# A change to a kernel

A Trainium2 kernel in raw Bass. Each change is traced through the code before it is run; then its result is given, and at the end why.

## The inputs

From the reference program:

~~~python
D_MODEL = 1024
BATCH = 1
SEQ = 512
DEPTH = 1
CTX_LEN = 256
GRID_W = 64
FOURIER_W = 512
FOURIER_GROUPS = 8
RWKV_W = D_MODEL - FOURIER_W
HEAD = 64
N_HEADS = RWKV_W // HEAD
N_DIR = 2
DECAY_RANK = 64
ICLR_RANK = 64
GATE_RANK = 128
D_FF = 2816
RWKV_PROJ_W = 3 * RWKV_W + N_DIR * DECAY_RANK + N_DIR * ICLR_RANK + GATE_RANK
PROJ_W = FOURIER_W + RWKV_PROJ_W
NORM_EPS = 1e-6
GN_EPS = 64e-5
KK_EPS = 1e-12
N_HEADS_2 = 8
HEAD_DIM = 64
D_ATT = N_HEADS_2 * HEAD_DIM
WIN_ROWS_MAX = 8
WIN_COLS = 16
D_CONV = 512
CONV_WIDTH = 31
N_GROUPS = 4
EXPERTS_PER_GROUP = 8
N_EXPERTS = N_GROUPS * EXPERTS_PER_GROUP
TOP_K_IN_GROUP = 2
D_EXPERT = 512
MOE_BLOCK = 128
NEG_INF = -1e30
Q0 = 0
K0 = Q0 + D_ATT
V0 = K0 + D_ATT
GLU0 = V0 + D_ATT
GA0 = GLU0 + 2 * D_CONV
GB0 = GA0 + D_MODEL
D_IN = GB0 + D_MODEL
_drawn_inputs = setup_inputs
def setup_inputs(seed=0):
    out = dict(first_inputs(seed))
    for name, value in second_inputs(seed + 1).items():
        if name != "x":
            out[name + "_2"] = value
    return out
def setup_inputs(seed=0):
    import zlib
    import numpy as np
    out = dict(_drawn_inputs(seed))
    spreads = {}
    factors = {'ctx': 3.136,
     'c_ctx': 5.579,
     'norm1_g': 2.714,
     'norm2_g': 3.098,
     'decay_w2': 8.0,
     'iclr_a2': 5.759,
     'k_k': 8.0,
     'k_a': 5.389,
     'gn_g': 8.0,
     'gn_b': 8.0,
     'fourier_g': 4.579,
     'ffn_conv_b': 6.745,
     'ctx_2': 3.907,
     'b_mod_2': 6.845,
     'norm_mix_2': 8.0,
     'rpb_2': 8.0,
     'conv_b_2': 8.0,
     'conv_ln_g_2': 8.0,
     'conv_ln_b_2': 8.0,
     'norm_ffn_2': 4.977,
     'b_router_group_2': 8.0,
     'b_router_expert_2': 8.0,
     'final_norm_2': 2.832}
    for name, (base, spread) in spreads.items():
        noise = np.random.default_rng([zlib.crc32(name.encode()), seed]).standard_normal(out[name].shape)
        drawn = base * np.exp(spread * noise) if base else spread * noise
        out[name] = jnp.asarray(drawn.astype(out[name].dtype))
    for name, factor in factors.items():
        out[name] = (out[name] * factor).astype(out[name].dtype)
    return out
~~~

## The kernel

This version passes the check below. Parts that the changes do not touch are left out, as marked.

~~~python
import collections
import itertools
import numpy as np
import concourse.bass as bass
import concourse.mybir as mybir
from concourse.alu_op_type import AluOpType as ALU
ACT = mybir.ActivationFunctionType
F32 = mybir.dt.float32
I32 = mybir.dt.int32
U32 = mybir.dt.uint32
AX = mybir.AxisListType.X
ADD, SUB, MUL, MAX = ALU.add, ALU.subtract, ALU.mult, ALU.max
P = 128
D, KD = 1024, 8
SEQ, CTX = 512, 256
ALL = CTX + SEQ
GRID_W, ROWS = 64, SEQ // 64
# ... lines 18 to 20 left out
N_CTX, N_CHUNK = CTX // CHUNK, ALL // CHUNK
D_FF = 2816
KF = D_FF // P
# ... lines 24 to 35 left out
RING, SLOT = 4, 2048
MOD_FIRST = [0, 4, 1, 5, 2, 6, 3, 7]
FIRST_ORDER = [*range(8, 16), *range(4, 8), 16, 17, 18]
BLOCK, SPAN = 16, 32
WINDOW, BIAS_OF = (0, 8, 24, 32), (0, 1, 1, 2)
def columns(fields):
    at, out = 0, {}
# ... lines 43 to 81 left out
    for t2 in range(2):
# ... lines 83 to 89 left out
        of, at = p[:, None] % BLOCK + (0, 16, 48)[y], np.arange(SPAN)[None] + (0, 8, 32)[y]
# ... lines 91 to 107 left out
    half = SEQ // 2 + 1
# ... lines 109 to 118 left out
    q, row, col = np.arange(P)[:, None, None, None], np.arange(ROWS)[None, None, :, None], np.arange(SPAN)[None, None, None, :]
    first = np.array((0, -8, -16))[None, :, None, None]
# ... lines 121 to 141 left out
    bias = np.concatenate([one["b_router_group_2"][0], one["b_router_expert_2"][0]])
# ... lines 143 to 146 left out
        both = np.stack([one[a][0], one[b]])
# ... lines 148 to 151 left out
    w_up = one["ffn_w_up"][0]
    up = np.stack([w_up[:, :D_FF].reshape(D, KF, P), w_up[:, D_FF:].reshape(D, KF, P)], 2)
# ... lines 154 to 160 left out
        "w_up": tiled(np.ascontiguousarray(up.reshape(D, 2 * D_FF)), 256),
# ... lines 162 to 178 left out
        self.psum = nc.alloc_psum_tensor("psum", [P, 4096], F32)
        self.bank = [self.psum[:, 512 * i:512 * i + 512] for i in range(8)]
        self.vec = self.mem[:, 0:N_COL]
        self.const = self.mem[:, N_COL:N_COL + N_CONST]
        at = N_COL + N_CONST
        self.mod = [self.mem[:, at + 96 * b:at + 96 * b + 96].rearrange("p (m t) -> p m t", t=2) for b in range(2)]
# ... lines 185 to 187 left out
        self.silu = [self.mem[:, at + 16 * b:at + 16 * b + 16] for b in range(2)]
# ... lines 189 to 195 left out
        self.freed = {}
        self.stream = []
        self.place = {}
# ... lines 199 to 201 left out
    def sem(self, name):
        s = self.named.pop(name, None) or self.nc.alloc_semaphore(name)
        self.live.append(s)
        return s
# ... lines 206 to 209 left out
        self.freed = {g: [] for g in self.freed}
    def v(self, name, i=0, n=1):
        return self.vec[:, COL[name] + i:COL[name] + i + n]
    def c(self, name, i=0, n=128):
        return self.const[:, CAT[name] + i:CAT[name] + i + n]
    def at(self, words, n):
        assert self.free_at + words + n <= 53100, (self.free_at + words + n)
        return self.mem[:, self.free_at + words:self.free_at + words + n]
    def slot(self, g, n=SLOT):
        a = self.ring_at + (g % RING) * SLOT
        return self.mem[:, a:a + n]
    def weights_ready(self, pe, g):
        pe.wait_ge(self.w_loaded[g % RING], 16 * (g // RING + 1))
    def put(self, name, tile, use=""):
        self.place[name + use, tile] = len(self.stream)
        self.stream.append(self.d[name][tile])
    def number(self, name, tile):
        return self.place[name, tile]
    def frees(self, numbers, sem, per=1):
        for i, g in enumerate(numbers):
            self.freed[g] = [(sem, per * (i + 1))]
# ... lines 231 to 233 left out
    def send_weights(self, sp, upto=None):
# ... lines 235 to 248 left out
    for kt in range(KD):
# ... lines 250 to 263 left out
        last = pe.matmul(bank[g:g + 32, :], k.c("pick", 31 - j // 4, 32), x, start=j < 4, stop=j >= len(pieces) - 4, skip_group_check=True)
# ... lines 265 to 267 left out
        last = pe.matmul(bank[:, at + 16 * q:at + 16 * q + 8], rows[:, P * q:P * q + P], k.c("by_piece", 0, 8),
                         start=True, stop=True, skip_group_check=True)
    return last
def mod_add_bias(k, dve, bank, at, b, m0, t, n, added, value):
    four = lambda x: x.rearrange("p (j q) -> p j q", q=4)
    mod = k.mod[b][:, :, t]
    sums = bank[:, at:at + 64].rearrange("p (q j) -> p j q", q=4)[:, 0:n]
    bias = k.v(("ada_b", "b_mod")[b], m0, 4 * n)
# ... lines 276 to 286 left out
    def __init__(self, k, name, src, dst, parts, gain, shift, after=None):
        self.src, self.dst, self.parts, self.gain, self.shift, self.after = src, dst, parts, gain, shift, after
        self.done = k.sem(name + "_applied")
# ... lines 290 to 294 left out
        for kt in range(KD):
# ... lines 296 to 298 left out
    def ready(self, pe, kt, i):
        pe.wait_ge(self.done, len(self.parts) * kt + i + 1)
# ... lines 301 to 305 left out
    at = work + KD * ALL
# ... lines 307 to 311 left out
    landed = [k.sem(f"start_x{i}") for i in range(4)]
# ... lines 313 to 319 left out
    mod = k.mod[0]
# ... lines 321 to 341 left out
        for kt in range(KD):
# ... lines 343 to 392 left out
        for kt in range(KD):
# ... lines 394 to 425 left out
                dve.tensor_tensor(halves, halves, spread, MUL).then_inc(s["normal"], 1)
# ... lines 427 to 439 left out
    def __init__(self, k, name, work, stat, spread, tiles=KD, second=None, stat2=None):
# ... lines 441 to 451 left out
        ins = act.activation(halved(out) if len(src.shape) == 3 else out, src, ACT.Square)
# ... lines 453 to 457 left out
        for n, bank in enumerate((self.stat, self.stat2) if self.second else (self.stat,)):
# ... lines 459 to 487 left out
    acc, rows = mod_places
# ... lines 489 to 781 left out
                    dve.tensor_tensor(prods[ct], K[:, 0, ct, CTX:ALL], in_time(1, K[:, 1, ct, CTX:ALL]), ADD).then_inc(s["both"], 1)
# ... lines 783 to 811 left out
        last = eng.tensor_tensor(x[:, 0:j, j:32], x[:, 0:j, j:32], part, ADD).then_inc(step, 1)
# ... lines 813 to 819 left out
    N = ring(0, 4096).rearrange("p (n q c) -> p n q c", n=8, q=8)
# ... lines 821 to 824 left out
    S, tmp_p = pair(work[:, 10240:10752], 8), work[:, 10752:11008]
# ... lines 826 to 848 left out
    both = [(q, h) for q in range(8) for h in range(2)]
# ... lines 850 to 865 left out
    half = lambda i, x: k.psum[:, 512 + 1024 * i:1536 + 1024 * i].rearrange("p (g x t) -> p g x t", g=8, x=2)[:, :, x]
# ... lines 867 to 958 left out
        def lower(c, bank, pieces=both):
# ... lines 960 to 1065 left out
        ready = lambda n: both[2 * 4 * (n % 2) + 2 * (n // 2):2 * 4 * (n % 2) + 2 * (n // 2) + 2]
# ... lines 1067 to 1347 left out
    def __init__(self, k, name, per, tiles_of, rhs, gate, x, dst, banks=(0, 1, 2, 3), norm=None):
        self.k, self.per, self.tiles_of, self.rhs, self.gate, self.x, self.dst = k, per, tiles_of, rhs, gate, x, dst
        self.banks, self.norm = [k.bank[b] for b in banks], norm
        self.summed, self.done = k.sem(name + "_summed"), k.sem(name + "_done")
# ... lines 1352 to 1373 left out
    N, COLS = KF // 2, SEQ // 2
# ... lines 1375 to 1377 left out
        self.k, self.gate, self.x = k, gate, x
        wide = lambda at: k.at(at, n * c).rearrange("p (k t) -> p k t", k=n)
        narrow = lambda at: k.at(at, n * P).rearrange("p (k m) -> p k m", k=n)
        self.b11, self.b12, self.b21, self.b22 = rhs[:, 0:n, 0:c], rhs[:, 0:n, c:2 * c], rhs[:, n:2 * n, 0:c], rhs[:, n:2 * n, c:2 * c]
        self.t1, self.t2, self.t3, self.t4 = wide(t_at), wide(t_at + n * c), self.b12, wide(t4_at)
        self.s1, self.s2, self.s4 = (narrow(s_at + n * P * i) for i in range(3))
        self.p1, self.p2, self.p3, self.p4, self.p5, self.p6, self.p7 = before.p1, before.p2, before.p3, before.p4, before.p5, before.p6, before.p7
        self.s1_made, self.s2_made, self.s3_made, self.s4_made, self.t_made = (
            before.s1_made, before.s2_made, before.s3_made, before.s4_made, before.t_made)
# ... lines 1387 to 1396 left out
    def weights(self, p, i):
        return self.k.slot(self.tile(p, i), self.N * P).rearrange("p (k m) -> p k m", k=self.N)
    def bank(self, b):
        return self.k.bank[b][:, 0:self.COLS]
    def landed(self, eng, p, *tiles):
        for i in tiles:
            self.k.weights_ready(eng, self.tile(p, i))
# ... lines 1404 to 1414 left out
    def make_s3(self, dve, p):
        dve.tensor_tensor(self.weights(p, 2), self.weights(p, 0), self.weights(p, 2), SUB).then_inc(self.s3_made, 1)
# ... lines 1417 to 1422 left out
    def make_t1(self, dve):
        dve.tensor_tensor(self.t1, self.b12, self.b11, SUB).then_inc(self.t_made, 1)
    def make_t2(self, dve):
        dve.wait_ge(self.t_made, self.old + 1)
        dve.tensor_tensor(self.t2, self.b22, self.t1, SUB).then_inc(self.t_made, 1)
    def make_t3(self, dve):
        dve.tensor_tensor(self.t3, self.b22, self.b12, SUB).then_inc(self.t_made, 1)
    def make_t4(self, dve):
        dve.wait_ge(self.t_made, self.old + 3)
        dve.tensor_tensor(self.t4, self.b21, self.t2, SUB).then_inc(self.t_made, 1)
    def product(self, pe, bank, w, rhs, first, last, done):
        for i in range(self.N):
            ins = pe.matmul(self.bank(bank), w[:, i], rhs[:, i], start=first and i == 0, stop=last and i == self.N - 1, skip_group_check=True)
        ins.then_inc(done, 1)
# ... lines 1437 to 1472 left out
    def add(self, dve, p, row, half, bank, done):
        m = 2 * p + row
        x = self.x[:, m, self.COLS * half:self.COLS * half + self.COLS]
        dve.scalar_tensor_tensor(out=x, in0=self.bank(bank), scalar=self.gate(m), in1=x, op0=MUL, op1=ADD).then_inc(done, 1)
# ... lines 1477 to 1510 left out
class SevenSquare:
    N, COLS, PAIRS = KD // 2, SEQ // 2, KD // 2
    def __init__(self, k, name, rhs, gate, x, dst, banks, s_places, t_places, v_kept):
        n, c = self.N, self.COLS
        self.k, self.name, self.gate, self.x, self.dst = k, name, gate, x, dst
        self.X, self.V, self.Z, self.W = banks
        self.b11, self.b12, self.b21, self.b22 = rhs
        self.s1, self.s2, self.s4 = ([s.rearrange("p (k m) -> p k m", k=n) for s in places] for places in s_places)
        self.t1, self.t2, self.t4 = t_places
        self.t3, self.kept, self.v_kept = self.b12, v_kept, k.sem(name + "_v_kept")
        self.p1, self.p2, self.p3, self.p4, self.p5, self.p6, self.p7 = (k.sem(f"seven_product_{i}") for i in range(1, 8))
        self.s1_made, self.s2_made, self.s3_made, self.s4_made, self.t_made = (k.sem("seven_" + x) for x in ("s1", "s2", "s3", "s4", "t"))
# ... lines 1523 to 1529 left out
    def landed(self, eng, p):
        self.k.weights_ready(eng, self.k.number(self.name, p))
    def make_s1(self, dve, p):
        self.landed(dve, p)
        dve.tensor_tensor(self.s1[p], self.quarter(p, 1, 0), self.quarter(p, 1, 1), ADD).then_inc(self.s1_made, 1)
    def make_s2(self, dve, p):
        dve.wait_ge(self.s1_made, p + 1)
        dve.tensor_tensor(self.s2[p], self.s1[p], self.quarter(p, 0, 0), SUB).then_inc(self.s2_made, 1)
    def make_s3(self, dve, p):
        dve.wait_ge(self.s1_made, p + 1)
        dve.tensor_tensor(self.quarter(p, 1, 0), self.quarter(p, 0, 0), self.quarter(p, 1, 0), SUB).then_inc(self.s3_made, 1)
    def make_s4(self, dve, p):
        dve.wait_ge(self.s2_made, p + 1)
        dve.tensor_tensor(self.s4[p], self.quarter(p, 0, 1), self.s2[p], SUB).then_inc(self.s4_made, 1)
    def make_t1(self, dve):
        dve.tensor_tensor(self.t1, self.b12, self.b11, SUB).then_inc(self.t_made, 1)
    def make_t2(self, dve):
        dve.wait_ge(self.t_made, 1)
        dve.tensor_tensor(self.t2, self.b22, self.t1, SUB).then_inc(self.t_made, 1)
    def make_t3(self, dve):
        dve.wait_ge(self.t_made, 1)
        dve.tensor_tensor(self.t3, self.b22, self.b12, SUB).then_inc(self.t_made, 1)
    def make_t4(self, dve):
        dve.wait_ge(self.t_made, 2)
        dve.tensor_tensor(self.t4, self.b21, self.t2, SUB).then_inc(self.t_made, 1)
    def product(self, pe, bank, w, rhs, first, last, done):
        for i in range(self.N):
            ins = pe.matmul(bank, w[:, i], rhs[:, i], start=first and i == 0, stop=last and i == self.N - 1, skip_group_check=True)
        ins.then_inc(done, 1)
    def do_p1(self, pe, p):
        self.landed(pe, p)
        self.product(pe, self.X[p], self.quarter(p, 0, 0), self.b11, True, False, self.p1)
    def do_p5(self, pe, p):
        pe.wait_ge(self.s1_made, p + 1)
        pe.wait_ge(self.t_made, 1)
        self.product(pe, self.V[p], self.s1[p], self.t1, True, True, self.p5)
    def do_p2(self, pe, p):
        if p:
            pe.wait_ge(self.z_added, p)
        self.product(pe, self.Z, self.quarter(p, 0, 1), self.b21, True, True, self.p2)
    def do_p6(self, pe, p):
# ... lines 1571 to 1574 left out
    def do_p3(self, pe, p):
# ... lines 1576 to 1579 left out
    def do_p7(self, pe, p):
# ... lines 1581 to 1584 left out
    def do_p4(self, pe, p):
        pe.wait_ge(self.t_made, 4)
        pe.wait_ge(self.v_added, p + 1)
        self.product(pe, self.X[p], self.quarter(p, 1, 1), self.t4, False, True, self.p4)
    def keep_v(self, act, p):
        act.wait_ge(self.p5, p + 1)
        act.activation(self.kept[:, p], self.V[p], ACT.Copy).then_inc(self.v_kept, 1)
# ... lines 1592 to 1596 left out
    def add(self, dve, p, row, half, new, done):
        dve.scalar_tensor_tensor(out=self.out(p, row, half), in0=new, scalar=self.gate(2 * p + row), in1=self.out(p, row, half),
                                 op0=MUL, op1=ADD).then_inc(done, 1)
# ... lines 1600 to 1613 left out
    def add_v12(self, dve, p):
        dve.wait_ge(self.v_kept, p + 1)
        dve.wait_ge(self.w_added, p + 1)
        self.add(dve, p, 0, 1, self.kept[:, p], self.v12_added)
    def add_v(self, dve, p):
        dve.wait_ge(self.p7, p + 1)
# ... lines 1620 to 1623 left out
    def add_x(self, dve, p):
        dve.wait_ge(self.p4, p + 1)
# ... lines 1626 to 1630 left out
    def pair_added(self, dve, p):
# ... lines 1632 to 1640 left out
        if p + 1 < self.PAIRS:
            self.prepare(dve, p + 1)
            self.make_s3(dve, p + 1)
# ... lines 1644 to 1646 left out
    def square(self, act, norm, m):
        if m % 2 == 0:
            act.wait_ge(self.z_added, m // 2 + 1)
            act.wait_ge(self.v12_added, m // 2 + 1)
        else:
# ... lines 1652 to 1659 stand in the diff
        self.mm, self.rows_done, self.turned, self.added, self.ready = (k.sem("mod2_" + n) for n in ("mm", "rows", "turned", "added", "c32"))
        for g in range(MOD_APART):
            k.freed[k.number("ada2", g)] = [(self.mm, g + 1)]
    def load_apart(self, sp):
        for w, g in zip(self.apart, range(MOD_APART, 8)):
            sp.dma_start(w, self.k.d["ada2"][g]).then_inc(self.apart_landed, 16)
    def rows_by_product(self, pe, g):
# ... lines 1667 to 1675 left out
        if g == 0:
            pe.wait_ge(self.ready, 1)
        for kt in range(KD):
# ... lines 1679 to 1681 left out
        last.then_inc(self.mm, 1)
    def take_rows(self, act, b):
        act.wait_ge(self.mm, 2 * b + 2)
        act.activation(self.rows[:, 512 * b:512 * b + 512], self.k.bank[self.BANKS[b]][:, :], ACT.Copy).then_inc(self.rows_done, 1)
    def turn(self, pe):
        k = self.k
        pe.wait_ge(self.rows_done, 4)
# ... lines 1689 to 1692 left out
    def add(self, dve):
        k = self.k
        mod = k.mod[1]
# ... lines 1696 to 1702 left out
        gain = k.small[:, 24:40].rearrange("p (k t) -> p k t", t=2)
# ... lines 1704 to 1706 left out
class LateMod:
    def __init__(self, k, acc, rows, banks, buffers):
        self.k, self.acc, self.rows, self.sums, self.turned_to = k, acc, rows, *banks
# ... lines 1710 to 1717 left out
    def slot(self, dve, i):
        acc = self.acc[:, 256 * i:256 * i + 256]
# ... lines 1720 to 1732 left out
    def take_rows(self, act):
        act.wait_ge(self.mm, 1)
        act.activation(self.rows, self.sums[:, :], ACT.Copy).then_inc(self.rows_done, 1)
# ... lines 1736 to 1738 left out
    def add(self, dve):
        dve.wait_ge(self.turned, 1)
        mod_add_bias(self.k, dve, self.turned_to, 64, 1, 16, 0, 8, self.added, 0)
# ... lines 1742 to 1871 left out
def w_o_part(k, mix, gate, x, x4, norm, gains, shift, expert_gate, gate_row, w_router, work, r_root, experts):
# ... lines 1873 to 1880 left out
    bias = k.v("router_b", 0, 36)
# ... lines 1882 to 1965 left out
class ContextNorm:
    def __init__(self, k, x, squares, work, bank):
        self.k, self.x, self.squares, self.bank = k, x, squares, bank
        self.root, self.inverse = k.at(work, 64), k.at(work + 64, 64)
        self.landed, self.sq, self.summed, self.rooted, self.inverted, self.spread_done, self.done = (
            k.sem("context_" + n) for n in ("landed", "squared", "summed", "rooted", "inverted", "spread", "normal"))
        self.modulated = k.sem("context_modulated")
    def square(self, act):
        act.wait_ge(self.landed, 16)
# ... lines 1975 to 1984 left out
    def take_root(self, act):
        act.wait_ge(self.summed, 1)
        act.activation(self.root, self.bank[:, 128:192], ACT.Sqrt, bias=self.k.v("eps_norm"), scale=1.0 / D).then_inc(self.rooted, 1)
# ... lines 1988 to 1996 left out
    def normalize(self, dve):
        dve.wait_ge(self.spread_done, 1)
        r = self.bank[:, 256:512].rearrange("p (k t) -> p k t", k=1).broadcast_to([P, KD, CTX])
        dve.tensor_tensor(self.x, self.x, r, MUL).then_inc(self.done, 1)
    def modulate(self, act):
        shift, gain = self.k.mod[1], self.k.small[:, 24:40].rearrange("p (k t) -> p k t", t=2)
# ... lines 2003 to 2065 stand in the diff
            down.do_p6(pe, 0)
            down.do_p7(pe, 0)
            down.do_p4(pe, 0)
            for p in pairs[1:]:
                if p == 1:
                    pe.wait_ge(mod.added, 1)
                down.do_p1(pe, p)
                down.do_p2(pe, p)
# ... lines 2074 to 2084 left out
            pe.wait_ge(context.modulated, KD)
# ... lines 2086 to 2091 left out
            pe.wait_ge(s["inverse1"], 1)
# ... lines 2093 to 2095 left out
            last.then_inc(s["spread2"], 1)
            pe.wait_ge(down.v22_added, down.old + KD // 2)
            proj.context_keys(pe, 2)
            pe.wait_ge(down.x_added, down.old + KD // 2)
            proj.context_keys(pe, 3)
            proj.tensor(pe)
        @block.scalar
# ... lines 2103 to 2126 stand in the diff
                down.square(act, norm, m)
                if m == 3:
                    context.take_root(act)
                if m == 5:
                    act.wait_ge(mod.added, 4)
                    context.modulate(act)
            act.wait_ge(s["total"], 1)
            act.activation(norm.root, total, ACT.Sqrt).then_inc(norm.rooted, 1)
            act.activation(root1, norm.stat[:, 0:P], ACT.Sqrt, bias=k.v("eps_norm"), scale=1.0 / D).then_inc(s["root1"], 1)
# ... lines 2136 to 2174 stand in the diff
            down.add_w(dve, 0)
            down.add_v12(dve, 0)
            mod.add(dve)
            down.add_v(dve, 0)
            down.add_v22(dve, 0)
            down.add_x(dve, 0)
            for p in pairs[1:]:
                down.make_s1(dve, p)
# ... lines 2183 to 2198 left out
            dve.tensor_scalar(total, norm.stat[:, 0:P], 1e-6 / D, 1e-12, MUL, ADD).then_inc(s["both"], 1)
            dve.wait_ge(s["both"], 1)
            dve.scalar_tensor_tensor(out=total, in0=norm.stat2[:, 0:P], scalar=1.0 / D, in1=total, op0=MUL, op1=ADD).then_inc(s["total"], 1)
            norm.invert(dve)
            dve.wait_ge(s["root1"], 1)
            dve.reciprocal(inverse1, root1).then_inc(s["inverse1"], 1)
            dve.wait_ge(norm.spread_done, 1)
            proj.normalize(dve, norm.out)
            dve.wait_ge(s["spread2"], 1)
            proj.vector(dve, k.bank[7])
def block_one(k):
    nc, d = k.nc, k.d
    three = lambda at, n, w: k.at(at, n * w).rearrange("p (n w) -> p n w", n=n)
    four = lambda at, t: k.at(at, 2 * 4 * t).rearrange("p (d c t) -> p d c t", d=2, c=4)
    h, x0 = three(0, KD, ALL), three(6144, KD, ALL)
    m1 = k.mod[0]
# ... lines 2215 to 2258 left out
    x1, h2 = three(30208, KD, SEQ), three(35840, KD, SEQ)
# ... lines 2260 to 2263 left out
    v_kept = left[:, 4:8, 2 * CTX:ALL]
    norm2, gains2 = Norm(k, "norm2", 22528, k.bank[4], k.bank[6]), k.small[:, 16:24]
    mod = SecondMod(k, k.at(25600, 2048), k.at(25088, 256).rearrange("p (k m) -> p k m", k=KD), [k.at(17408 + SLOT * i, SLOT) for i in range(2)])
    quarters_of = mixed_at[:, 0:8:2], mixed_at[:, 1:8:2], gated[:, :, 0:256], gated[:, :, 256:512]
    mixed_out = mix_out_stage(k, Y, bonus_v, gd, g2, gated, mixed, 30208, k.bank[2], quarters_of, lambda m: m1[:, 16 + m, 0:1], x, x_loads, x1, norm2, gains2, mod,
                  s_places, t_places, v_kept)
    hidden = three(0, KF, SEQ)
# ... lines 2271 to 2279 stand in the diff
    for h in range(2):
        b = bias[:, h].rearrange("p (y r c) -> p y r c", y=3, r=ROWS)
        ins = pool.tensor_tensor(b, b, neg, ADD)
    ins.then_inc(done, 1)
class SecondProjection:
    N, COLS = KD // 2, SEQ // 2
    X, Z, V = (4, 5), 0, (1, 2)
    BANKS = (3, 0, 2, 1)
    PAIRS = ([("w_in2_g", g, "u") for g in range(2)] + [("w_in2_g", g, "sig") for g in range(2, 4)] + [("w_in2_q", g, "k") for g in (2, 3)]
# ... lines 2289 to 2292 left out
    def __init__(self, k, x2, context):
        n, c, d = self.N, self.COLS, k.nc.dram_tensor
        three = lambda at, n, w: k.at(at, n * w).rearrange("p (n w) -> p n w", n=n)
# ... lines 2296 to 2311 left out
        self.p1, self.p2, self.p3, self.p4, self.p5, self.p6, self.p7 = (k.sem(f"proj2_product_{i}") for i in range(1, 8))
# ... lines 2313 to 2317 left out
        for p in range(len(self.PAIRS)):
            k.freed[self.tile(p)] = [(self.p4, p + 1), (s["s4"], p + 1)]
# ... lines 2320 to 2322 left out
    def weights(self, p, row, half):
        w = self.k.slot(self.tile(p)).rearrange("p (k m) -> p k m", k=KD)
        return w[:, self.N * half:self.N * half + self.N, P * row:P * row + P]
# ... lines 2326 to 2358 left out
    def make_s3(self, eng, p):
        self.k.weights_ready(eng, self.tile(p))
        a11, a21 = self.weights(p, 0, 0), self.weights(p, 1, 0)
# ... lines 2362 to 2380 left out
    def product(self, pe, bank, w, rhs, first, last, done):
        for i in range(self.N):
            ins = pe.matmul(self.bank(bank), w[:, i], rhs[:, i], start=first and i == 0, stop=last and i == self.N - 1, skip_group_check=True)
        ins.then_inc(done, 1)
    def do_p1(self, pe, p):
        self.k.weights_ready(pe, self.tile(p))
# ... lines 2387 to 2389 left out
    def do_p2(self, pe, p):
# ... lines 2391 to 2395 left out
    def do_p6(self, pe, p):
# ... lines 2397 to 2400 left out
    def do_p5(self, pe, p):
# ... lines 2402 to 2410 left out
    def do_p4(self, pe, p):
        pe.wait_ge(self.s["t"], 4)
        pe.wait_ge(self.s["v_kept"], p + 1)
        self.product(pe, self.X[p % 2], self.weights(p, 1, 1), self.t4, False, True, self.p4)
    def do_p3(self, pe, p):
        pe.wait_ge(self.s["s4"], p + 1)
        pe.wait_ge(self.s["c22"], p + 1)
        self.product(pe, self.V[p % 2], self.s4[p % 2], self.b22, False, True, self.p3)
# ... lines 2419 to 2540 left out
    def add(self, dve, p, row, half, bank, kept, done):
        dve.tensor_tensor(self.place(p, row, half), self.bank(bank), kept, ADD).then_inc(self.s[done], 1)
    def c11(self, dve, p):
        dve.wait_ge(self.s["a_kept"], p + 1)
        dve.wait_ge(self.p2, p + 1)
        self.add(dve, p, 0, 0, self.Z, self.a_kept, "c11")
    def c22(self, dve, p):
        dve.wait_ge(self.s["v_kept"], p + 1)
        dve.wait_ge(self.p5, p + 1)
        self.add(dve, p, 1, 1, self.V[p % 2], self.v_kept, "c22")
    def c12(self, dve, p):
        dve.wait_ge(self.s["u_kept"], p + 1)
        dve.wait_ge(self.p3, p + 1)
        self.add(dve, p, 0, 1, self.V[p % 2], self.u_kept[p % 2], "c12")
# ... lines 2555 to 2625 left out
def attention_stage(k, q, kf, v_ctx, v_win, att, biases, sums, work_p, work_t, reload):
    nc = k.nc
    NB, N = 3, 16
# ... lines 2629 to 3043 left out
class Experts:
    SLOTS = 9
# ... lines 3046 to 3111 left out
def moe_stage(k, out, route, experts, gain, shift, zero, table, gather_rows, y_dram, at_rows, at_work, gate_row, weights, last_token, slot_weight, x_out):
    nc = k.nc
    LAST = N_TURN - 1
# ... lines 3115 to 3244 left out
    with nc.Block("w_o_and_experts") as block:
# ... lines 3246 to 3345 left out
        def _(dve):
# ... lines 3347 to 3364 left out
            def scale(tt):
# ... lines 3366 to 3401 left out
def block_two(k, proj):
    nc, d = k.nc, k.d
    three = lambda at, n, w: k.at(at, n * w).rearrange("p (n w) -> p n w", n=n)
    x = three(0, KD, SEQ)
    m2 = k.mod[1]
    q, kf, v_tok, v_win, ga, gb, conv = proj.q, proj.kf, proj.v_tok, proj.v_win, proj.ga, proj.gb, proj.conv
    biases = [proj.bias0, k.at(9216, 1536).rearrange("p (h w) -> p h w", h=2)]
    att = three(32896, 4, SEQ)
    attention_stage(k, q, kf, v_tok, v_win, att, biases, k.at(5632, 40), k.at(6144, 3072), k.at(39040, 2048),
                    (x, proj.x_dram))
    mix = three(34944, 8, SEQ)
# ... lines 3413 to 3419 stand in the diff
    weights = k.at(4672, 8).rearrange("p (t c) -> p t c", t=4)
    k.over_f, k.over_i = k.at(4680, OVER + 2), k.at(4700, OVER + 2).bitcast(I32)
    h_dram = nc.dram_tensor("h_rows", [SEQ, D], F32, kind="Internal").ap()
    y_dram = nc.dram_tensor("y_rows", [N_PAIR, D], F32, kind="Internal").ap()
    last_token, slot_weight = k.at(4660, 1), k.at(4661, 1)
    gate_row = k.const[:, CAT["scan_l"]:CAT["scan_l"] + D]
    assert CAT["scan_l"] + D <= CAT["before"]
    gather_rows = Gather(k, table, h_dram, 0)
    norm_ffn, gains = Norm(k, "norm_ffn", 39424, k.bank[4], None), k.small[:, 48:56]
    r_root, shift = k.small[:, 56:60], m2[:, 24:32, 0]
# ... lines 3430 to 3484 left out
~~~

## The check

Each version is built for the chip and then run in the instruction-level simulator with its race detector on. The run must end, and the outputs must be finite and agree with the reference within bounds. A version can fail by a data race, a semaphore race, a deadlock, NaN or inf, wrong values, a read of memory that it has not written, or a refusal by the build. The simulator fills memory that was never written with NaN and refuses most reads of bytes that still belong to an earlier tile.

## Change 1, to the kernel above

~~~diff
--- before.py
+++ after.py
@@ -1652,8 +1652,213 @@
             act.wait_ge(self.v22_added, m // 2 + 1)
             act.wait_ge(self.x_added, m // 2 + 1)
         norm.square(act, m, self.dst[:, m])
+class SevenUp:
+    N, COLS, PADS = KD // 2, SEQ // 2, 3
+    OWN = 3
+    OPS = 2 * (9 - OWN)
+    def __init__(self, k, h, hidden, pad_at, s12_at, t_at, kept_at, q_at, part_at, s4_at):
+        n, c = self.N, self.COLS
+        self.k, self.h, self.hidden = k, h, hidden
+        three = lambda at, w: k.at(at, n * w).rearrange("p (k w) -> p k w", k=n)
+        self.b11, self.b12, self.b21, self.b22 = h[:, 0:n, 0:c], h[:, 0:n, c:2 * c], h[:, n:2 * n, 0:c], h[:, n:2 * n, c:2 * c]
+        self.t1, self.t2, self.t3, self.t4 = three(t_at, c), three(t_at + n * c, c), self.b12, three(t_at + 2 * n * c, c)
+        self.s1, self.s2 = ([three(s12_at + n * P * (2 * i + b), P) for b in range(2)] for i in range(2))
+        self.s4 = [three(s4_at + n * P * b, P) for b in range(2)]
+        self.a_keep, self.v_keep, self.u_keep = ([k.at(at + c * b, c) for b in range(2)] for at in kept_at)
+        padw = (ROWS + 2) * (GRID_W + 2)
+        self.pad_flat = k.at(pad_at, self.PADS * 2 * padw).rearrange("p (n r c) -> p n r c", n=2 * self.PADS, r=ROWS + 2)
+        self.pad = k.at(pad_at, self.PADS * 2 * padw).rearrange("p (n h r c) -> p n h r c", n=self.PADS, h=2, r=ROWS + 2)
+        self.q = k.at(q_at, 4 * SEQ).rearrange("p (b h r c) -> p b h r c", b=2, h=2, r=ROWS)
+        self.term = [k.at(at, SEQ).rearrange("p (r c) -> p r c", r=ROWS) for at in part_at]
+        self.p1, self.p2, self.p3, self.p4, self.p5, self.p6, self.p7 = (k.sem(f"up_product_{i}") for i in range(1, 8))
+        self.s1_made, self.s2_made, self.s3_made, self.s4_made, self.t_made = (k.sem("up_" + n) for n in ("s1", "s2", "s3", "s4", "t"))
+        self.a_kept, self.u_kept, self.v_kept = (k.sem("up_" + n + "_kept") for n in "auv")
+        self.c11_done, self.c12_done, self.c21_done, self.c22_done = (k.sem("up_" + n) for n in ("c11", "c12", "c21", "c22"))
+        self.zeroed, self.own, self.joined, self.tap, self.tapped, self.silu, self.made = (
+            k.sem("up_" + n) for n in ("zeroed", "own_taps", "joined", "tap", "tapped", "silu", "hidden"))
+        for m in range(KF):
+            k.freed[k.number("w_up", m)] = [(self.p4, m + 1), (self.s4_made, m + 1)]
+    def weights(self, m, row, half):
+        w = self.k.slot(self.k.number("w_up", m)).rearrange("p (k h m) -> p k h m", k=KD, h=2)
+        return w[:, self.N * half:self.N * half + self.N, row]
+    def landed(self, eng, m):
+        self.k.weights_ready(eng, self.k.number("w_up", m))
+    def x_bank(self, m):
+        return self.k.bank[2 + m % 2][:, 0:self.COLS]
+    def v_bank(self, m):
+        return self.k.bank[4 + m % 2][:, 0:self.COLS]
+    def z_bank(self):
+        return self.k.bank[6][:, 0:self.COLS]
+    def acc(self, row):
+        return self.k.bank[row][:, :]
+    def place(self, m, row, half):
+        return self.pad[:, m % self.PADS, row, 1 + 4 * half:5 + 4 * half, 1:GRID_W + 1]
+    def window(self, m, row, i):
+        return self.pad[:, m % self.PADS, row, i // 3:i // 3 + ROWS, i % 3:i % 3 + GRID_W]
+    def tap_weight(self, m, row, i):
+        return self.k.v("ffn_conv_w", i * 2 * KF + m + KF * row)
+    def zero_borders(self, pool):
+        pool.memset(self.pad_flat[:, :, 0:ROWS + 2:ROWS + 1, :], 0.0).then_inc(self.zeroed, 1)
+        pool.memset(self.pad_flat[:, :, 1:ROWS + 1, 0:GRID_W + 2:GRID_W + 1], 0.0).then_inc(self.zeroed, 1)
+    def make_s1(self, pool, m):
+        self.landed(pool, m)
+        if m >= 2:
+            pool.wait_ge(self.p5, m - 1)
+        pool.tensor_tensor(self.s1[m % 2], self.weights(m, 1, 0), self.weights(m, 1, 1), ADD).then_inc(self.s1_made, 1)
+    def make_s2(self, pool, m):
+        pool.wait_ge(self.s1_made, m + 1)
+        if m >= 2:
+            pool.wait_ge(self.p6, m - 1)
+        pool.tensor_tensor(self.s2[m % 2], self.s1[m % 2], self.weights(m, 0, 0), SUB).then_inc(self.s2_made, 1)
+    def make_s3(self, pool, m):
+        a21 = self.weights(m, 1, 0)
+        pool.tensor_tensor(a21, self.weights(m, 0, 0), a21, SUB).then_inc(self.s3_made, 1)
+    def make_s4(self, pool, m):
+        pool.wait_ge(self.s2_made, m + 1)
+        if m >= 2:
+            pool.wait_ge(self.p3, m - 1)
+        pool.tensor_tensor(self.s4[m % 2], self.weights(m, 0, 1), self.s2[m % 2], SUB).then_inc(self.s4_made, 1)
+    def join(self, pool, m, row, i):
+        n = 2 * (i - 1) + 1 - row
+        pool.wait_ge(self.own, 2 * self.OWN * m + self.own_number(row, i))
+        if i > 1:
+            pool.wait_ge(self.joined, 2 * (self.OWN - 1) * m + n - 1)
+        q = self.q[:, m % 2, row]
+        pool.tensor_tensor(q, q, self.term[1 - row], ADD).then_inc(self.joined, 1)
+    def own_number(self, row, i):
+        return 2 * i + 2 - row if i > 1 else 2 * (1 - row) + i + 1
+    def own_tap(self, act, m, row, i):
+        before = self.joined, 2 * (self.OWN - 1) * m + 2 * (i - 2) + 2 - row
+        if i == 0:
+            if row == 1:
+                act.wait_ge(self.c21_done, m + 1)
+                act.wait_ge(self.c22_done, m + 1)
+            else:
+                act.wait_ge(self.c11_done, m + 1)
+                act.wait_ge(self.c12_done, m + 1)
+            if m >= 2:
+                act.wait_ge(self.tapped, 2 * m - 2)
+            act.activation(self.q[:, m % 2, row], self.window(m, row, i), ACT.Identity, bias=self.k.v("ffn_conv_b", m + KF * row),
+                           scale=self.tap_weight(m, row, i)).then_inc(self.own, 1)
+        else:
+            if m or i > 1:
+                act.wait_ge(*before)
+            act.activation(self.term[1 - row], self.window(m, row, i), ACT.Copy, scale=self.tap_weight(m, row, i)).then_inc(self.own, 1)
+    def make_t1(self, dve, done):
+        dve.wait_ge(done, self.N)
+        dve.tensor_tensor(self.t1, self.b12, self.b11, SUB).then_inc(self.t_made, 1)
+    def make_t2(self, dve, done):
+        dve.wait_ge(done, KD)
+        dve.wait_ge(self.t_made, 1)
+        dve.tensor_tensor(self.t2, self.b22, self.t1, SUB).then_inc(self.t_made, 1)
+    def make_t3(self, dve):
+        dve.tensor_tensor(self.t3, self.b22, self.b12, SUB).then_inc(self.t_made, 1)
+    def make_t4(self, dve):
+        dve.wait_ge(self.t_made, 3)
+        dve.tensor_tensor(self.t4, self.b21, self.t2, SUB).then_inc(self.t_made, 1)
+    def product(self, pe, bank, w, rhs, first, last, done):
+        for i in range(self.N):
+            ins = pe.matmul(bank, w[:, i], rhs[:, i], start=first and i == 0, stop=last and i == self.N - 1, skip_group_check=True)
+        ins.then_inc(done, 1)
+    def do_p1(self, pe, m):
+        self.landed(pe, m)
+        if m >= 2:
+            pe.wait_ge(self.c21_done, m - 1)
+        self.product(pe, self.x_bank(m), self.weights(m, 0, 0), self.b11, True, False, self.p1)
+    def do_p2(self, pe, m):
+        if m:
+            pe.wait_ge(self.c11_done, m)
+        self.product(pe, self.z_bank(), self.weights(m, 0, 1), self.b21, True, True, self.p2)
+    def do_p3(self, pe, m):
+        pe.wait_ge(self.s4_made, m + 1)
+        pe.wait_ge(self.c22_done, m + 1)
+        self.product(pe, self.v_bank(m), self.s4[m % 2], self.b22, False, True, self.p3)
+    def do_p4(self, pe, m):
+        if m == 0:
+            pe.wait_ge(self.t_made, 4)
+        pe.wait_ge(self.v_kept, m + 1)
+        self.product(pe, self.x_bank(m), self.weights(m, 1, 1), self.t4, False, True, self.p4)
+    def do_p5(self, pe, m):
+        pe.wait_ge(self.s1_made, m + 1)
+        if m == 0:
+            pe.wait_ge(self.t_made, 1)
+        if m >= 2:
+            pe.wait_ge(self.c12_done, m - 1)
+        self.product(pe, self.v_bank(m), self.s1[m % 2], self.t1, True, False, self.p5)
+    def do_p6(self, pe, m):
+        pe.wait_ge(self.s2_made, m + 1)
+        if m == 0:
+            pe.wait_ge(self.t_made, 2)
+        pe.wait_ge(self.a_kept, m + 1)
+        self.product(pe, self.x_bank(m), self.s2[m % 2], self.t2, False, False, self.p6)
+    def do_p7(self, pe, m):
+        pe.wait_ge(self.s3_made, m + 1)
+        if m == 0:
+            pe.wait_ge(self.t_made, 3)
+        pe.wait_ge(self.u_kept, m + 1)
+        self.product(pe, self.x_bank(m), self.weights(m, 1, 0), self.t3, False, False, self.p7)
+    def keep_a(self, act, m):
+        act.wait_ge(self.p1, m + 1)
+        if m >= 2:
+            act.wait_ge(self.c11_done, m - 1)
+        act.activation(self.a_keep[m % 2], self.x_bank(m), ACT.Copy).then_inc(self.a_kept, 1)
+    def keep_u(self, act, m):
+        act.wait_ge(self.p6, m + 1)
+        if m >= 2:
+            act.wait_ge(self.c12_done, m - 1)
+        act.activation(self.u_keep[m % 2], self.x_bank(m), ACT.Copy).then_inc(self.u_kept, 1)
+    def keep_v(self, act, m):
+        act.wait_ge(self.p7, m + 1)
+        if m >= 2:
+            act.wait_ge(self.c22_done, m - 1)
+        act.activation(self.v_keep[m % 2], self.x_bank(m), ACT.Copy).then_inc(self.v_kept, 1)
+    def c21(self, act, m):
+        act.wait_ge(self.p4, m + 1)
+        if m >= self.PADS:
+            act.wait_ge(self.tapped, 2 * (m - self.PADS + 1))
+        act.activation(self.place(m, 1, 0), self.x_bank(m).rearrange("p (r c) -> p r c", r=4), ACT.Copy).then_inc(self.c21_done, 1)
+    def take_silu(self, act, m):
+        act.wait_ge(self.tapped, 2 * m + 1)
+        act.activation(self.hidden[:, m], self.acc(0), ACT.Silu).then_inc(self.silu, 1)
+    def add(self, dve, m, row, half, bank, kept, done):
+        if m >= self.PADS:
+            dve.wait_ge(self.tapped, 2 * (m - self.PADS + 1))
+        four = lambda x: x.rearrange("p (r c) -> p r c", r=4)
+        dve.tensor_tensor(self.place(m, row, half), four(bank), four(kept[m % 2]), ADD).then_inc(done, 1)
+    def c11(self, dve, m):
+        dve.wait_ge(self.p2, m + 1)
+        dve.wait_ge(self.a_kept, m + 1)
+        self.add(dve, m, 0, 0, self.z_bank(), self.a_keep, self.c11_done)
+    def c12(self, dve, m):
+        dve.wait_ge(self.p3, m + 1)
+        dve.wait_ge(self.u_kept, m + 1)
+        self.add(dve, m, 0, 1, self.v_bank(m), self.u_keep, self.c12_done)
+    def c22(self, dve, m):
+        dve.wait_ge(self.p5, m + 1)
+        dve.wait_ge(self.v_kept, m + 1)
+        self.add(dve, m, 1, 1, self.v_bank(m), self.v_keep, self.c22_done)
+    def taps(self, dve, m, first, end):
+        for j in range(first, end):
+            i, row = self.OWN + j // 2, j % 2
+            a = self.acc(row).rearrange("p (r c) -> p r c", r=ROWS)
+            if j < 2:
+                if m:
+                    dve.wait_ge(self.made, m)
+                if row:
+                    dve.wait_ge(self.c21_done, m + 1)
+                dve.wait_ge(self.joined, 2 * (self.OWN - 1) * m + 2 * (self.OWN - 1) - row)
+                base = self.q[:, m % 2, row]
+            else:
+                dve.wait_ge(self.tap, (self.OPS - 2) * m + j - 1)
+                base = a
+            dve.scalar_tensor_tensor(out=a, in0=self.window(m, row, i), scalar=self.tap_weight(m, row, i), in1=base, op0=MUL,
+                                     op1=ADD).then_inc(self.tap if i < 8 else self.tapped, 1)
+    def gate(self, dve, m):
+        dve.wait_ge(self.silu, m + 1)
+        dve.wait_ge(self.tapped, 2 * m + 2)
+        dve.tensor_tensor(self.hidden[:, m], self.acc(1), self.hidden[:, m], MUL).then_inc(self.made, 1)
 class SecondMod:
-    BANKS, TURNED = (5, 7, 2, 3), 1
+    BANKS, TURNED = (5, 7, 2, 3), 4
     def __init__(self, k, rows, c32, apart):
         self.k, self.rows, self.c32, self.apart = k, rows, c32, apart
         self.apart_landed = k.sem("mod2_apart_landed")
@@ -2003,63 +2208,88 @@
         act.wait_ge(self.done, 1)
         for kt in range(KD):
             act.activation(self.x[:, kt], self.x[:, kt], ACT.Identity, bias=shift[:, kt, 1:2], scale=gain[:, kt, 1:2]).then_inc(self.modulated, 1)
-def ffn_stage(k, norm2, x1, gain, shift, h, hidden, work, down_args, mod, norm, context, proj):
+def ffn_stage(k, norm2, x1, gain, shift, h, hidden, up_places, down_args, mod, norm, context, proj):
     nc = k.nc
-    NP = 3
-    PADW = (ROWS + 2) * (GRID_W + 2)
-    pad = k.at(work, NP * 2 * PADW).rearrange("p (n h r c) -> p n h r c", n=NP, h=2, r=ROWS + 2)
-    acc = k.at(work + NP * 2 * PADW, 2 * 2 * SEQ).rearrange("p (n h r c) -> p n h r c", n=2, h=2, r=ROWS)
-    s = {n: k.sem("ffn_" + n) for n in ("normal", "zeroed", "up_mm", "padded", "tap", "tapped", "silu", "hidden", "both", "total",
-                                        "root1", "inverse1", "spread2")}
+    s = {n: k.sem("ffn_" + n) for n in ("normal", "both", "total", "root1", "inverse1", "spread2")}
     apply = Applied(k, "norm2", h, h, [(0, SEQ)], gain, shift, after=s["normal"])
-    k.frees([k.number("w_up", m) for m in range(KF)], s["up_mm"])
+    up = SevenUp(k, h, hidden, *up_places)
     down = SevenDown(k, *down_args)
     pairs = range(KD // 2)
     quarter = k.at(40448, 3 * P)
     total, root1, inverse1 = (quarter[:, P * i:P * i + P] for i in range(3))
-    flat = lambda x: x.rearrange("p r c -> p (r c)")
     with nc.Block("ffn_up") as block:
         @block.sync
         def _(sp):
             k.send_weights(sp, k.number("w_up", 8))
             mod.load_apart(sp)
             k.send_weights(sp, k.number("w_down", 4))
-            sp.wait_ge(s["up_mm"], KF)
+            sp.wait_ge(up.p3, KF)
             sp.dma_start(context.x, k.d["ctx2"]).then_inc(context.landed, 16)
             k.send_weights(sp, k.number("w_in2_v", 1) + 1)
             sp.wait_ge(down.p4, down.old + KD // 2)
             proj.sync(sp)
         @block.gpsimd
         def _(pool):
-            pool.memset(k.at(work, NP * 2 * PADW), 0.0).then_inc(s["zeroed"], 1)
+            for make in (up.make_s1, up.make_s2, up.make_s3, up.make_s4):
+                make(pool, 0)
+            up.zero_borders(pool)
+            for p in range(KF + 1):
+                if p + 1 < KF:
+                    up.make_s1(pool, p + 1)
+                    up.make_s2(pool, p + 1)
+                if p:
+                    up.join(pool, p - 1, 1, 1)
+                if p + 1 < KF:
+                    up.make_s3(pool, p + 1)
+                if p:
+                    up.join(pool, p - 1, 0, 1)
+                if p + 1 < KF:
+                    up.make_s4(pool, p + 1)
+                if p:
+                    up.join(pool, p - 1, 1, 2)
+                    up.join(pool, p - 1, 0, 2)
+            pool.wait_ge(mod.mm, 8)
+            down.make_s1(pool, 0)
+            down.make_s2(pool, 0)
+            down.make_s4(pool, 0)
+            down.make_s3(pool, 0)
             proj.pool(pool)
         @block.tensor
         def _(pe):
             for g in range(2, MOD_EARLY):
                 mod.rows_by_product(pe, g)
+            for kt in range(KD // 2):
+                apply.ready(pe, kt, 0)
+            up.do_p1(pe, 0)
+            apply.ready(pe, KD - 1, 0)
+            up.do_p2(pe, 0)
+            pe.wait_ge(mod.rows_done, 1)
             for m in range(KF):
-                g = k.number("w_up", m)
-                k.weights_ready(pe, g)
-                w = k.slot(g).rearrange("p (k h m) -> p k h m", k=KD, h=2)
-                if m == 2:
-                    pe.wait_ge(mod.rows_done, 1)
-                if m >= 3:
-                    pe.wait_ge(s["padded"], m - 2)
-                for h2 in range(2):
-                    for kt in range(KD):
-                        if m == 0 and h2 == 0:
-                            apply.ready(pe, kt, 0)
-                        last = pe.matmul(k.bank[2 * (m % 3) + h2][:, :], w[:, kt, h2], h[:, kt], start=kt == 0, stop=kt == KD - 1)
-                last.then_inc(s["up_mm"], 1)
-            pe.wait_ge(s["padded"], KF - 2)
+                if m == 0:
+                    up.do_p5(pe, m)
+                    up.do_p6(pe, m)
+                else:
+                    up.do_p6(pe, m)
+                    up.do_p3(pe, m - 1)
+                    up.do_p5(pe, m)
+                up.do_p7(pe, m)
+                if m + 1 < KF:
+                    up.do_p1(pe, m + 1)
+                up.do_p4(pe, m)
+                if m + 1 < KF:
+                    up.do_p2(pe, m + 1)
+            up.do_p3(pe, KF - 1)
             for g in range(MOD_EARLY, 8):
+                if g == 4:
+                    pe.wait_ge(up.c21_done, KF)
                 mod.rows_by_product(pe, g)
-            pe.wait_ge(s["hidden"], KF // 2)
+            pe.wait_ge(up.made, KF // 2)
+            pe.wait_ge(up.c11_done, KF)
             down.do_p1(pe, 0)
-            pe.wait_ge(s["padded"], KF)
+            pe.wait_ge(up.c12_done, KF)
             mod.turn(pe)
             pe.wait_ge(mod.rows_done, 2)
-            pe.wait_ge(s["hidden"], KF)
+            pe.wait_ge(up.made, KF)
             down.do_p2(pe, 0)
             down.do_p3(pe, 0)
             down.do_p5(pe, 0)
@@ -2103,24 +2333,30 @@
         def _(act):
             apply.apply(act)
             mod.take_rows(act, 0)
-            act.wait_ge(s["zeroed"], 1)
-            for m in range(KF + 1):
-                if m == KF:
-                    mod.take_rows(act, 1)
-                    mod.take_rows(act, 2)
-                    mod.take_rows(act, 3)
-                if m < KF:
-                    act.wait_ge(s["up_mm"], m + 1)
-                    if m >= NP:
-                        act.wait_ge(s["tapped"], 2 * (m - NP + 1))
-                    for h2 in range(2):
-                        ins = act.activation(pad[:, m % NP, h2, 1:ROWS + 1, 1:GRID_W + 1],
-                                             k.bank[2 * (m % 3) + h2][:, :].rearrange("p (r c) -> p r c", r=ROWS), ACT.Copy)
-                    ins.then_inc(s["padded"], 1)
-                if m >= 1:
-                    act.wait_ge(s["tapped"], 2 * m - 1)
-                    g = flat(acc[:, (m - 1) % 2, 0])
-                    act.activation(g, g, ACT.Silu).then_inc(s["silu"], 1)
+            up.keep_a(act, 0)
+            act.wait_ge(up.zeroed, 2)
+            for p in range(KF + 3):
+                if p >= 3:
+                    up.take_silu(act, p - 3)
+                if p < KF:
+                    up.keep_u(act, p)
+                if 1 <= p <= KF:
+                    for i in range(2):
+                        up.own_tap(act, p - 1, 1, i)
+                    for i in range(2):
+                        up.own_tap(act, p - 1, 0, i)
+                    up.own_tap(act, p - 1, 1, 2)
+                if p < KF:
+                    up.keep_v(act, p)
+                if 1 <= p <= KF:
+                    up.own_tap(act, p - 1, 0, 2)
+                if p + 1 < KF:
+                    up.keep_a(act, p + 1)
+                if p < KF:
+                    up.c21(act, p)
+                if p == KF + 1:
+                    for b in range(1, 4):
+                        mod.take_rows(act, b)
             warm_root(k, act)
             context.square(act)
             for m in range(KD):
@@ -2136,39 +2372,34 @@
             proj.scalar(act)
         @block.vector
         def _(dve):
-            def product(m):
-                dve.wait_ge(s["silu"], m + 1)
-                dve.wait_ge(s["tapped"], 2 * m + 2)
-                dve.tensor_tensor(hidden[:, m], flat(acc[:, m % 2, 0]), flat(acc[:, m % 2, 1]), MUL).then_inc(s["hidden"], 1)
             for kt in range(KD):
                 dve.tensor_tensor(h[:, kt], x1[:, kt], norm2.out[:, :], MUL).then_inc(s["normal"], 1)
-            for m in range(KF):
-                dve.wait_ge(s["padded"], m + 1)
-                for i in range(9):
-                    for h2 in range(2):
-                        t = m + KF * h2
-                        a = acc[:, m % 2, h2]
-                        src = pad[:, m % NP, h2, i // 3:i // 3 + ROWS, i % 3:i % 3 + GRID_W]
-                        w = k.v("ffn_conv_w", i * 2 * KF + t)
-                        if i == 0:
-                            ins = dve.tensor_scalar(a, src, w, k.v("ffn_conv_b", t), MUL, ADD)
-                        else:
-                            dve.wait_ge(s["tap"], 16 * m + 2 * i + h2 - 1)
-                            ins = dve.scalar_tensor_tensor(out=a, in0=src, scalar=w, in1=a, op0=MUL, op1=ADD)
-                        ins.then_inc(s["tap" if i < 8 else "tapped"], 1)
-                    if i == 1 and m:
-                        product(m - 1)
-            product(KF - 1)
-            dve.wait_ge(mod.mm, 8)
-            down.make_s1(dve, 0)
-            down.make_s2(dve, 0)
-            down.make_s4(dve, 0)
-            dve.wait_ge(s["hidden"], KF)
+            up.make_t1(dve, apply.done)
+            up.make_t2(dve, apply.done)
+            up.make_t3(dve)
+            up.make_t4(dve)
+            dve.wait_ge(up.zeroed, 2)
+            for p in range(KF + 3):
+                if p < KF:
+                    up.c11(dve, p)
+                if p >= 3:
+                    up.gate(dve, p - 3)
+                if 2 <= p < KF + 2:
+                    up.taps(dve, p - 2, 0, 4)
+                if 1 <= p <= KF:
+                    up.c12(dve, p - 1)
+                if 2 <= p < KF + 2:
+                    up.taps(dve, p - 2, 4, 8)
+                if p < KF:
+                    up.c22(dve, p)
+                if 2 <= p < KF + 2:
+                    up.taps(dve, p - 2, 8, up.OPS)
+            dve.wait_ge(up.made, KF)
+            dve.wait_ge(up.p3, KF)
             down.make_t1(dve)
             down.add_a(dve, 0)
             down.make_t2(dve)
             down.add_z(dve, 0)
-            down.make_s3(dve, 0)
             down.make_t3(dve)
             down.make_t4(dve)
             down.add_u(dve, 0)
@@ -2271,9 +2502,11 @@
     final1 = Norm(k, "final1", 27648, k.bank[4], k.bank[6], second=lambda m: k.v("final_g", m), stat2=k.bank[5])
     context = ContextNorm(k, three(35840, KD, CTX), three(37888, KD, CTX), 34560, k.bank[3])
     proj = SecondProjection(k, x1, context.x)
-    ffn_stage(k, norm2, x1, lambda kt, i: gains2[:, kt:kt + 1], lambda kt, i: m1[:, 24 + kt, 0:1], h2, hidden, 11264,
+    ffn_stage(k, norm2, x1, lambda kt, i: gains2[:, kt:kt + 1], lambda kt, i: m1[:, 24 + kt, 0:1], h2, hidden,
+              (11264, 15224, 21504, (39936, 24576, 35328), 27648, (29696, 40448), 34304),
               (mixed_out, hidden, lambda m: m1[:, 40 + m, 0:1], x1, 11264, 21632, 17408), mod, final1,
               context, proj)
+    k.retire()
     return proj
 def mask_bias(k, pool, bias, done):
     neg = k.c("window_neg", 0, 96).rearrange("p (y r c) -> p y r c", y=3, r=1).broadcast_to([P, 3, ROWS, SPAN])
@@ -3413,7 +3646,6 @@
     x4 = three(6144, KD, SEQ)
     merge_stage(k, att, conv, ga, gb, mix, Norm(k, "layer_norm", 6144, k.bank[4], k.bank[6], tiles=KC), k.at(7424, P))
     k.frees_later([k.number("w_o", g) for g in range(4)], "w_o_summed", 2)
-    k.retire()
     experts = Experts(k, 10240)
     w_router = three(4096, KD, 64)
     table = k.at(4608, 2 * N_COLS).bitcast(I32).rearrange("p (b t) -> p b t", t=2)
~~~

### Trace

1. Hunks in order.
- `SevenUp` added: seven-product (Winograd) w_up. PSUM: `acc` banks 0/1, X 2/3, V 4/5, Z 6. Three padded tiles; first three taps on scalar and gpsimd, the last six on vector.
- `SecondMod.TURNED` goes from bank 1 to bank 4.
- `ffn_stage`: the old pad, acc and seven semaphores go; sync waits `up.p3`; gpsimd makes s1..s4, joins, and `down`'s s for pair 0; the tensor, scalar and vector queues are rewritten.
- `block_one`: new places, and `k.retire()` after `ffn_stage`.
- `block_two`: its `k.retire()` goes.

2. Places, in words. Pad 11264 + 3·2·660 = 15224. s1/s2 15224 + 2048 = 17272, below the apart buffers at 17408..21504. t1, t2, t4 21504..24576. v_keep 24576..25088; then c32 at 25088 and rows 25600..27648. q 27648..29696, term[0] to 30208 where x1 begins. x1 ends at 34304, s4 34304..35328, u_keep to 35840, h2 to 39936, a_keep to 40448, term[1] to 40960. No overlap among printed live buffers, and `hidden` ends at 11264.

3. Algebra. s1=a21+a22, s2=s1−a11, s3=a11−a21, s4=a12−s2; t1=b12−b11, t2=b22−t1, t3=b22−b12, t4=b21−t2. X holds P1, then +P6 (u), then +P7 (v), then +P4 = C21. V holds P5, and C22=v+P5; then +P3, and C12=u+P5+P3. Z=P2, C11=P1+P2. This is correct.
t3 overwrites b12: `make_t2` has already waited `t_made` 1, so t1 has read b12, and no product reads raw b12. t1 waits done 4, covering kt 0..3; t2 waits 8.

4. PSUM. X: p6 waits `a_kept`, p7 `u_kept`, p4 `v_kept`; p1(m) waits `c21_done` m−1, which for m=2 is tile 0. V: p3 waits `c22_done` m+1, p5(m) waits `c12_done` m−1. Z: p2(m) waits `c11_done` m. Each bank has one open group, so the `first_mm` clearing of the whole bank, as the Trainium skill's PSUM page describes it, harms no neighbour.
Bank 6 was handed to norm2, but `apply.ready(pe, KD - 1, 0)` precedes p2(0). Bank 5 is first written by p5(1), after `rows_done` 1.

5. Taps. Scalar issues (1,0),(1,1),(0,0),(0,1),(1,2),(0,2); `own_number` gives 1,2,3,4,5,6. Joins (1,1),(0,1),(1,2),(0,2) have n=0..3, and i=2 waits 4m+1 and 4m+2, exactly the same row's first join.
Could a term be overwritten before its join? For i=1, row 1 waits 4m−1 and row 0 waits 4m: the previous tile's third and fourth joins. For i=2 the waits are 4m+1 and 4m+2. All exact. q[m%2] is rewritten after `tapped` 2m−2, the end of tile m−2.
Vector: j=0 waits `joined` 4m+4, j=1 4m+3 plus `c21_done`. `OPS`=12, ten `tap` increments a tile; j=2 waits 10m+1, j=10 waits 10m+9, its own row each time. Next tile's j=0 waits `made` m, which follows silu's read of bank 0.
Pad reuse, m=3: `tapped` 2 is all of tile 0; scalar's and gpsimd's work on it comes before through `joined`.

6. Operands. Vector adds take one PSUM input; `taps` reads SBUF window plus q or acc, fp32 into PSUM; `gate` has one PSUM input. Gpsimd touches SBUF only. Border memsets: rows 0 and 9, columns 0 and 65, both waited through `zeroed` 2. Scalar Copy with a per-partition scale: the skill's ScalarE page allows scale as a pointer operand.

7. Is there a cycle? Steady trip p. Vector c11(p) needs p2(p), the end of tensor trip p−1, which needs `v_kept` p from scalar trip p−1. Scalar keep_u(p) needs p6(p), hence s2(p) from gpsimd trip p−1. own(p−1,0,0) needs c12(p−1), behind vector taps(p−2), behind gpsimd's joins of p−2, whose s4(p) needs only p3(p−2). keep_v(p) needs s3(p), behind join(p−2,1,1). own(p−1,1,2) needs join(p−1,1,1), behind s1/s2(p+1), which need p5/p6(p−1). All point backwards.
First trip: keep_u, keep_v, keep_a(1), c21 on scalar agree with p5, p6, p7, p1(1), p4 on tensor. Last: at scalar p=23 `take_rows` waits mm 8; tensor needs only s4, c22, c21 of tile 21 and loaded rows, then silu(21) follows at p=24. No cycle.

8. Weights. Slots are freed by p4 and `s4_made`. p1, p2, p7 precede p4 on tensor, and s3 precedes through p7's wait. s3 in place on a21 follows s1, since make_s2 waits `s1_made`. s-buffer reuse waits p5, p6, p3 of m−2. Keep buffers wait c11, c12, c22 of m−2.

9. End of the up phase. mm 8 comes after every up product on tensor, so gpsimd may overwrite the apart buffers and, if `down`'s s area ends at 21632, the first 128 words of t1. `down`'s temporaries over pad, s and t on vector follow `made` KF and `p3` KF. The context load over h waits `p3` KF, the last read of h and t; scalar's later context work follows that load, so root at 34560 over s4 is safe. `quarter` over term[1] follows the joins.
s1..s4 of `down` are now incremented by gpsimd for pair 0 and vector afterwards. Is that ordered? Vector passes `add_x(dve, 0)`, which waits p4, before make_s1(1), and tensor consumed pair 0's sums before p4. Ordered, provided the products wait for their sums; the `do_p*` lines of `SevenDown` are left out. Its make_s bodies are only partly printed, but the order s1, s2, s4, s3 keeps a21 intact for s1, provided make_s2 waits `s1_made` as in `SevenUp`.

10. Banks at the handover. `do_p1(0)` is held by `c11_done` KF, matching bank 6; p2 onward by `made` KF, freeing 0/1. `turn` writes bank 4 after `c12_done` KF, the last reader of V. `down`'s banks are not printed, but final1 keeps stat in 4 and stat2 in 5, and tensor waits `mod.added` 1 before pair 1. Rows into banks 2/3 wait `c21_done` KF at g=4; `MOD_EARLY` is left out, though the old bank use bounds it.

11. `retire`. It empties `freed` and probably returns semaphores. All the proj methods that `ffn_stage` calls run inside the ffn_up block, and attention receives buffers but no proj semaphore. `w_o` frees are now registered after it and kept. Semaphores grow by 26−7 = 19 in ffn, and the earlier retire separates block one from attention. The total cannot be formed.

12. Weighing: no printed fault. The riskiest new access is `down`'s s4 made by gpsimd over t1's tail, closed by `pool.wait_ge(mod.mm, 8)`; next is `turn` into bank 4, closed by `up.c12_done`. Residual risk lies in unprinted bank lists, places and the moved retire. The forecast is a pass.

Verdict before the run: it passes the check (chance of passing: 81 in 100).

### Result

The version passed the check. It also gave the right result on a Trainium2 chip.

## Why change 1 passed

A near version failed with a data race:

~~~text
PsumBankConflict: PSUM bank conflict (core 0): Activation READ(psum) and the earlier PE WRITE(psum) both use PSUM bank 4, partitions 0-31, and nothing orders them: the earlier instruction is PE instruction #3112 and engine Activation is only synchronized with PE instructions through #3108.
Prior Instruction I-6775 :  PE Matmult out=[dt.float32@psum_set+2304:[[4096, 128], [1, 256]]] in=[dt.float32@mem_set+49235:[[53100, 128], [1, 256]], dt.float32@mem_set+6387:[[53100, 128], [1, 128]]] start_tensor_calc=False stop_tensor_calc=False tile_size=(128, 128) tile_position=(0, 0)  update:S[up_product_1]++1
[cut]
~~~

From that version to this one (the hunks that bear on the fault; 3 others are left out):

~~~diff
--- before.py
+++ after.py
@@ -1685,11 +1685,11 @@
         self.k.weights_ready(eng, self.k.number("w_up", m))
     def x_bank(self, m):
-        return self.k.bank[4][:, self.COLS * (m % 2):self.COLS * (m % 2) + self.COLS]
+        return self.k.bank[2 + m % 2][:, 0:self.COLS]
     def v_bank(self, m):
-        return self.k.bank[5][:, self.COLS * (m % 2):self.COLS * (m % 2) + self.COLS]
+        return self.k.bank[4 + m % 2][:, 0:self.COLS]
     def z_bank(self):
         return self.k.bank[6][:, 0:self.COLS]
-    def acc(self, m, row):
-        return self.k.bank[2 * (m % 2) + row][:, :]
+    def acc(self, row):
+        return self.k.bank[row][:, :]
     def place(self, m, row, half):
         return self.pad[:, m % self.PADS, row, 1 + 4 * half:5 + 4 * half, 1:GRID_W + 1]
@@ -1841,8 +1841,8 @@
         for j in range(first, end):
             i, row = self.OWN + j // 2, j % 2
-            a = self.acc(m, row).rearrange("p (r c) -> p r c", r=ROWS)
+            a = self.acc(row).rearrange("p (r c) -> p r c", r=ROWS)
             if j < 2:
-                if m >= 2:
-                    dve.wait_ge(self.made, m - 1)
+                if m:
+                    dve.wait_ge(self.made, m)
                 if row:
                     dve.wait_ge(self.c21_done, m + 1)
@@ -2384,4 +2383,6 @@
                 if p < KF:
                     up.c11(dve, p)
+                if p >= 3:
+                    up.gate(dve, p - 3)
                 if 2 <= p < KF + 2:
                     up.taps(dve, p - 2, 0, 4)
@@ -2390,6 +2391,4 @@
                 if 2 <= p < KF + 2:
                     up.taps(dve, p - 2, 4, 8)
-                if p >= 3:
-                    up.gate(dve, p - 3)
                 if p < KF:
                     up.c22(dve, p)
~~~

The risky spot is the accumulating X bank. Tensor issues `up.do_p1(pe, m + 1)` right after `up.do_p7(pe, m)`, while scalar's `keep_v(m)` waits for `p7` (and from tile 2 on for `c22_done` of tile m−2) and then reads `x_bank(m)`. No semaphore orders that read with product 1 of the next tile. What keeps it right is `return self.k.bank[2 + m % 2][:, 0:self.COLS]`: neighbouring tiles use different banks.

The near version put both parities into halves of bank 4. Its message shows a product-1 matmul (`update:S[up_product_1]++1`) writing 256 columns at 2304 = 4·512 + 256, the odd-tile half. Activation is ordered only through #3108; with four matmuls per product, #3112 is the end of the next product. The reader is likely `keep_v` of the even tile.

The deciding rule, in the message and in the Trainium skill's PSUM page, is that a conflict goes by bank and 32-partition quadrant, so disjoint columns do not help.

V is split the same way, into banks 4 and 5. That costs banks, so `acc` falls to banks 0 and 1; `dve.wait_ge(self.made, m)` guards their reuse, and `up.gate(dve, p - 3)` now stands before the taps that wait for it. With `gate` left after those taps the vector queue would block itself (not run).

The trace in hindsight. Step 4 bears on the outcome most, but closes it only in part: it treats the open group and `first_mm`, the waits inside one tile and those for the bank's next use, not the unordered pair `keep_v(m)` and product 1 of tile m+1. Step 5 cites "`made` m" without noting that `gate` must precede the taps on vector's own queue.

Step 12 is false in "over t1's tail": t1 starts at 21504, so the overlap up to 21632 is its first 128 words, as step 9 had it.

Steps 9, 10 and 11 lean on left-out lines (the `SevenDown` bodies and banks, `MOD_EARLY`, `retire`); the pass settles those doubts for the simulator, and the separate chip result was right too.

To carry over. When a rescheduled product lets TensorE start the next tile while another engine still reads the previous one, check that the two tiles lie in different PSUM banks (or at least different quadrants), since disjoint columns of one bank and 32-partition quadrant still collide.
